# A change to a kernel

A Trainium2 kernel in raw Bass. Each change is traced through the code before it is run; then its result is given, and at the end why.

## The inputs

From the reference program:

~~~python
D_MODEL = 1024
BATCH = 1
SEQ = 512
DEPTH = 1
DEC_BATCH = 1
DEC_SEQ = 32
PAST_LEN = 512
CHUNK = 64
Q_BLOCK = 128
EPS = 1e-6
NEG = -1e30
H_A = 8
DK_A = 64
DV_A = 2 * DK_A
H_B = 8
DK_B = 64
DV_B = 64
N_BUCKETS = 32
MAX_DIST = 128
N_BRANCH = 2
N_KEYS = 128
N_EXPERTS = N_KEYS * N_KEYS
PEER_HEADS = 8
PEER_TOPK = 16
D_QUERY = 256
PEER_BLOCK = 256
QA_W = H_A * 2 * DK_A
KA_W = H_A * 2 * DK_A
VA_W = H_A * DV_A
QB_W = H_B * DK_B
KB_W = H_B * DK_B
VB_W = H_B * DV_B
F_W = H_B
G_W = N_BRANCH * D_MODEL
PROJ_WIDTH = QA_W + KA_W + VA_W + QB_W + KB_W + VB_W + F_W + G_W
kernel_name = "diff_fox_peer_streaming_encoder_step"
_drawn_inputs = setup_inputs
def setup_inputs(seed: int = 0) -> dict:
    key = jax.random.key(seed)
    ks = jax.random.split(key, 26)
    f32 = jnp.float32
    def nrm(k, shape, scale):
        return jax.random.normal(k, shape, f32) * scale
    return {
        "x_prompt": nrm(ks[0], (BATCH, SEQ, D_MODEL), 1.0),
        "x_sample": nrm(ks[1], (DEC_BATCH, DEC_SEQ, D_MODEL), 1.0),
        "cache_a_k": nrm(ks[2], (DEPTH, DEC_BATCH, PAST_LEN, H_A, 2, DK_A), 1.0),
        "cache_a_v": nrm(ks[3], (DEPTH, DEC_BATCH, PAST_LEN, H_A, DV_A), 1.0),
        "cache_b_k": nrm(ks[4], (DEPTH, DEC_BATCH, PAST_LEN, H_B, DK_B), 1.0),
        "cache_b_v": nrm(ks[5], (DEPTH, DEC_BATCH, PAST_LEN, H_B, DV_B), 1.0),
        "cache_b_logf": jax.nn.log_sigmoid(3.0 + nrm(ks[6], (DEPTH, DEC_BATCH, PAST_LEN, H_B), 0.5)),
        "rel_bias": nrm(ks[7], (N_BUCKETS, H_A), 0.5),
        "w_in": nrm(ks[8], (DEPTH, D_MODEL, PROJ_WIDTH), D_MODEL ** -0.5),
        "b_f": 3.0 + nrm(ks[9], (DEPTH, H_B), 0.5),
        "lam_q1": nrm(ks[10], (DEPTH, DK_A), 0.1),
        "lam_k1": nrm(ks[11], (DEPTH, DK_A), 0.1),
        "lam_q2": nrm(ks[12], (DEPTH, DK_A), 0.1),
        "lam_k2": nrm(ks[13], (DEPTH, DK_A), 0.1),
        "subln_g": 1.0 + nrm(ks[14], (DEPTH, DV_A), 0.05),
        "w_pa": nrm(ks[15], (DEPTH, VA_W, D_MODEL), VA_W ** -0.5),
        "w_pb": nrm(ks[16], (DEPTH, VB_W, D_MODEL), VB_W ** -0.5),
        "w_o": nrm(ks[17], (DEPTH, D_MODEL, D_MODEL), D_MODEL ** -0.5),
        "norm1_g": 1.0 + nrm(ks[18], (DEPTH, D_MODEL), 0.05),
        "norm2_g": 1.0 + nrm(ks[19], (DEPTH, D_MODEL), 0.05),
        "peer_wq": nrm(ks[20], (DEPTH, D_MODEL, PEER_HEADS * D_QUERY), D_MODEL ** -0.5),
        "peer_subkeys": nrm(ks[21], (DEPTH, PEER_HEADS, 2, N_KEYS, D_QUERY // 2), (D_QUERY // 2) ** -0.5),
        "peer_u": nrm(ks[22], (DEPTH, N_EXPERTS, D_MODEL), D_MODEL ** -0.5),
        "peer_v": nrm(ks[23], (DEPTH, N_EXPERTS, D_MODEL), PEER_HEADS ** -0.5),
        "final_g": 1.0 + nrm(ks[24], (D_MODEL,), 0.05),
    }
def setup_inputs(seed=0):
    import zlib
    import numpy as np
    out = dict(_drawn_inputs(seed))
    spreads = {}
    factors = {'cache_b_logf': 4.621, 'lam_q1': 6.36}
    for name, (base, spread) in spreads.items():
        noise = np.random.default_rng([zlib.crc32(name.encode()), seed]).standard_normal(out[name].shape)
        drawn = base * np.exp(spread * noise) if base else spread * noise
        out[name] = __import__('jax').numpy.asarray(drawn.astype(out[name].dtype))
    for name, factor in factors.items():
        out[name] = (out[name] * factor).astype(out[name].dtype)
    return out
~~~

## The kernel

This version passes the check below. Parts that the changes do not touch are left out, as marked.

~~~python
import math
from contextlib import ExitStack
import concourse.bass as bass
import numpy as np
from concourse import mybir
F32 = mybir.dt.float32
I32 = mybir.dt.int32
U32 = mybir.dt.uint32
ALU = mybir.AluOpType
ACT = mybir.ActivationFunctionType
AX = mybir.AxisListType
P = 128
D = 1024
KT = D // P
SEQ = 512
DEC = 32
PAST = 512
NTOK = SEQ + DEC
TILES = 5
HEADS = 8
# ... lines 21 to 29 left out
TOPK = 16
WIDE_ROWS = 4
PAIRS = WIDE_ROWS * TOPK + (TOPK - WIDE_ROWS) * WIDE_ROWS
SLOTS = HEADS * TOPK
N_KEYS = 128
PC = 16
CW = 256
WBUFS = 3
RING = 8
BLOCK = 4
HALF = BLOCK // 2
DIAGS = 9
STAGES = 3
# ... lines 43 to 48 left out
TOPS = [(t, half) for t in range(TILES) for half in range(2 if t in SPLIT or t == JOINT else 1)]
# ... lines 50 to 70 left out
ZSTAGES = 4
# ... lines 72 to 74 left out
def rows_of(t):
    return P if t < TILES - 1 else DEC
# ... lines 77 to 80 left out
STEPS = [[v] for v in range(8)] + [[v, v + 1] for v in range(8, 16, 2)]
ATTEND, NORM_O, TURN_O = 1, 1 + len(STEPS) + 2, 2 + len(STEPS) + 2
# ... lines 83 to 90 left out
PACKS = 4
S_NORM, S_TURN = 1 + PACKS + 1, 2 + PACKS + 1
# ... lines 93 to 97 left out
def weight_items(event):
    what, i, p = event
    if what == "project":
        return [("z", p - 1) if p else ("f", 0)]
    if what != "front":
# ... lines 103 to 108 left out
        return [("q", p - QPROJ)]
    return [("sk", 0)] if p == SCORE else []
def weight_of(event):
    what, i, p = event
    if what == "project":
        return 11.5 if i == 1 else 4.6
    if i == 2 and (YPROJ <= p < NORM_X or QPROJ <= p < SCORE):
        return 4.5 if p < OPROJ else 3.0 if p < NORM_X else 2.7
# ... lines 117 to 123 stand in the diff
        return 4.4
    if p == 0:
        return 4.0
    if ATTEND <= p < NORM_O:
        return 5.0
    if p >= TOP:
        return 4.0 if i in SPLIT else 6.0
    if OPROJ <= p < NORM_X or QPROJ <= p < SCORE:
        return 1.8
    return 4.0 if p in (NORM_O, TURN_O, NORM_X, TURN_X) else 3.5
def wait_of(p):
    if ATTEND <= p < NORM_O or p >= TOP:
        return 5.0 if p < TOP else 4.0
    return 3.0 if p in (NORM_O, TURN_O, NORM_X, TURN_X) else 1.0
# ... lines 138 to 147 left out
def make_plan():
    plan = [("norm_h", 0, 0), ("turn_h", 0, 0), ("lambdas", 0, 0)]
    for i in range(HEADS):
        plan += [("project", 0, GROUP_ITEMS[i]), ("toeplitz", i, 0)]
    behind = {0: [("bias", 0, 0)], 1: [("norm_h", 1, 0), ("load_x", 2, 0)], 6: [("turn_h", 1, 0), ("mask", 0, 0)]}
    for n, i in enumerate(GROUP_ITEMS[HEADS:]):
        plan += [("project", 0, i)] + behind.get(n, [])
    gates, queries, keys = ([("project", g, i) for i in items]
                            for g, items in ((2, GATE_ITEMS), (4, QUERY_ITEMS), (1, KEY_ITEMS[:EARLY])))
    beside_front = {NORM_O: queries[:1], NORM_X: queries[1:2],
# ... lines 158 to 161 left out
    for n, part in enumerate(spread(gates, lambda e: 1.0, NORM_O)):
# ... lines 163 to 165 left out
    for p in range(PIECES):
        plan += [("front", 0, p)] + beside_front.get(p, [])
    for t in range(JOINT):
        ahead = [("project", 1, i) for i in KEY_ITEMS[EARLY:]] if t == 0 else []
        if t == 1:
            ahead = [("project", KEPT_Q, i) for i in QUERY_ITEMS] + [("project", KEPT, i) for i in GATE_ITEMS]
        ahead += [("front", t + 1, p) for p in range(YPROJ)]
        if t + 1 == JOINT:
            ahead += [("sample", TILES - 1, p) for p in range(S_TURN + 1)]
        ahead += [("front", t + 1, p) for p in range(YPROJ, PIECES)]
        late = OPENING if t else 0
        parts = [[]] * late + spread(ahead, weight_of, SLOTS // HALF - FINISHED - late)
        if t == 0:
            plan.append(parts[0].pop(0))
        for b in range(SLOTS // HALF):
# ... lines 181 to 188 left out
    for b in range(SLOTS // HALF):
# ... lines 190 to 194 left out
        if 26 <= b < 26 + 3 * 11 and b % 3 == 2:
            plan.append(("sample_top", TILES - 1, (b - 26) // 3))
        if b == 6:
            plan.append(("pack", TILES - 1, 0))
    for b in range(SLOTS // 4 // HALF):
        plan.append(("experts", TILES - 1, b))
        if b == CLOSED:
            plan.append(("finish", JOINT, 0))
    return plan + [("finish", TILES - 1, 0)]
# ... lines 204 to 213 left out
UNITS, SAVES, SAVED_BY = {}, {}, []
_n = 0
for _what, _g, _i in PLAN:
    if _what == "project":
# ... lines 218 to 222 left out
def landed_counts():
    count, out = [0] * WBUFS, []
    for n, _ in enumerate(WEIGHTS):
        count[n % WBUFS] += 16
        out.append(count[n % WBUFS])
    return out
LANDED = landed_counts()
def beside():
    out, stage, at = {}, "attend", None
    last = max(n for n, event in enumerate(PLAN) if event[0] == "front")
    for n, (what, i, p) in enumerate(PLAN):
        if what == "experts":
            at = (i, p)
            out[at] = "opening" if i and p < OPENING else stage if n < last else "nothing"
# ... lines 237 to 243 stand in the diff
                stage = "turn"
            out[at] = stage
# ... lines 246 to 257 stand in the diff
ADDERS = adder_counts()
def maker_counts():
    counts, out, stage = {"scalar": 0, "vector": 0}, [], beside()
    for s, (adder, n) in enumerate(ADDERS):
        who = "scalar" if stage[s // SLOTS, s % SLOTS // HALF] == "route" else "vector"
        counts[who] += adder == "tensor"
        out.append((who, counts[who]))
    return out
MAKERS = maker_counts()
def v_adds(who, s):
    return max([count for name, count in ADDERS[:s] if name == who], default=0)
# ... lines 269 to 387 left out
def build(nc, d):
    with ExitStack() as ctx:
        def sb(name, shape, dt=F32):
            return ctx.enter_context(nc.sbuf_tensor(name, shape, dt))
        def sem(name):
            return ctx.enter_context(nc.semaphore(name))
# ... lines 394 to 405 left out
        xb = sb("xb", [P, 2, D])
        spread_g = sb("spread_g", [P, 2, P])
        ident = sb("ident", [P, P])
# ... lines 409 to 419 left out
        vsum = sb("vsum", [P, D])
# ... lines 421 to 424 left out
        stage = sb("stage", [P, STAGES, BLOCK], I32)
# ... lines 426 to 435 left out
        sstat = sb("sstat", [P, 16])
# ... lines 437 to 443 left out
        most = max(cols_of_group(g) for g in range(len(GROUPS)))
# ... lines 445 to 476 left out
        acc = psum("acc", 1024)
        w_landed = [sem(f"w_landed{i}") for i in range(WBUFS)]
        w_used = sem("w_used")
        x_landed = [sem(f"x_landed{t}") for t in range(TILES)]
# ... lines 481 to 549 left out
        row_landed = [sem(f"row_landed{r}") for r in range(RING)]
        seeded = sem("seeded")
        dotted = sem("dotted")
        gelued = sem("gelued")
        coef_set = sem("coef_set")
        gel_weighed = sem("gel_weighed")
        diag_scaled = sem("diag_scaled")
        v_added = sem("v_added")
        v_added_dve = sem("v_added_dve")
# ... lines 559 to 565 stand in the diff
        logf_saved = sem("logf_saved")
        skew = nc.dram_tensor("skew", (HEADS, P * (REL + 1)), F32, kind="Internal").ap()
        zt_all = [nc.dram_tensor(f"zt{t}", (P, 28, rows_of(t)), F32, kind="Internal").ap() for t in (0, TILES - 1)]
        zt_mid = nc.dram_tensor("zt_mid", (TILES - 2, P, 28, P), F32, kind="Internal").ap()
        h_kept = nc.dram_tensor("h_kept", (P, KT, n2), F32, kind="Internal").ap()
        zt_joint = nc.dram_tensor("zt_joint", (P, 16, WIDE), F32, kind="Internal").ap()
        zt = [zt_all[0]] + [zt_mid[t] for t in range(TILES - 2)] + [zt_all[1]]
        z_first = {"qa": 0, "qb": 8, "g": 12}
# ... lines 574 to 589 left out
        def banks(t):
            return ps + ([acc[:, 0:512], acc[:, 512:1024]] if t == 0 else pz)
# ... lines 592 to 615 left out
        def slots_of(t):
            return SLOTS if t < 4 else SLOTS // 4
        @block.sync
        def _(sp):
# ... lines 620 to 653 left out
            for n, (kind, piece) in enumerate(WEIGHTS):
# ... lines 655 to 660 left out
                if n == WBUFS:
                    sp.dma_start(va[64:96, TILES - 1, :], d["norm2_g"].broadcast_to([32, D])).then_inc(rows_landed, 16)
# ... lines 663 to 675 left out
        def _(pool):
            nc.gpsimd.memset(ident[:, :], 0.0).then_inc(zeroed, 1)
# ... lines 678 to 695 left out
            def gather(k, a, slot, waits):
                for who, value in waits:
                    pool.wait_ge(who, value)
                if waits:
                    pool.sem_inc(slot_free, 1)
# ... lines 701 to 703 left out
                ).then_inc(row_landed[slot], 16)
            def experts(t, b, h):
# ... lines 706 to 714 left out
                if h == 0:
                    if q >= STAGES:
                        pool.wait_ge(dotted, s0 - BLOCK * (STAGES - 1))
# ... lines 718 to 720 left out
                for k in range(HALF * h, HALF * h + HALF):
                    s = s0 + k
                    waits = []
                    if s >= RING:
                        who, count = ADDERS[s - RING]
                        waits = [(dotted, s - RING + 1), (adders[who], count)]
                    gather(k, a, s % RING, waits)
# ... lines 728 to 731 left out
        def _(act):
            steps = [0]
            def step(ins):
                steps[0] += 1
                ins.then_inc(act_step, 1)
                act.wait_ge(act_step, steps[0])
# ... lines 738 to 742 left out
            def rms_root_(rows, a, b):
                norms[0] += 1
                act.wait_ge(ssq_mean, norms[0])
                nc.scalar.activation(sstat[rows, a:b], sst[rows, a:b], ACT.Sqrt).then_inc(rms_root, 1)
# ... lines 747 to 784 left out
            def keep_h(_, __):
                act.wait_ge(h_stored, 8 * TILES)
# ... lines 787 to 790 left out
            def project(g, i):
# ... lines 792 to 799 left out
                for m, unit in enumerate(units_of(g, i)):
                    z = UNITS[g, i] + m
                    bank = pz[z % 2]
# ... lines 803 to 818 left out
                    else:
# ... lines 820 to 824 left out
                        else:
                            b, turn = (SAVES[g, i] + m) % ZSTAGES, (SAVES[g, i] + m) // ZSTAGES
# ... lines 827 to 834 left out
                    if kind in z_first:
# ... lines 836 to 844 left out
                        else:
                            act.dma_start(zt_mid[1:3, :, k0, :].rearrange("t p q -> p t q"),
                                          dst[:, 0, 0:2 * P].rearrange("p (t q) -> p t q", q=P)).then_inc(z_saved[b], 16)
                            act.dma_start(zt[TILES - 1][:, k0, :], dst[:, 0, 2 * P:n]).then_inc(z_saved[b], 16)
# ... lines 849 to 855 left out
            def attend(t, s):
# ... lines 857 to 871 left out
            def sample(p):
# ... lines 873 to 903 left out
            def turn_o(t, j):
                nq = rows_of(t)
                bank = po if j == 1 else pt
# ... lines 907 to 913 left out
            def front(t, p):
# ... lines 915 to 925 left out
                elif p == TURN_O:
# ... lines 927 to 932 left out
                    act.dma_start(xb[0:nq, t % 2, :], x_rows(t)).then_inc(xres_landed, 16)
                    turn_o(t, 1)
                    turn_o(t, 2)
                elif p == NORM_X:
# ... lines 937 to 939 left out
                    rms_sum(xb[0:nq, t % 2, :], x2[0:nq, :], slice(0, nq), 0)
# ... lines 941 to 945 left out
                elif p == TURN_X:
                    for half, bank in enumerate((pt, po)):
                        act.wait_ge(xb_turned, 2 * t + half + 1)
                        nc.scalar.activation(fa(t).xbT[:, 4 * half:4 * half + 4, 0:nq],
                                             bank[:, 0:4 * nq].rearrange("p (k q) -> p k q", k=4), ACT.Copy
# ... lines 951 to 960 left out
                elif p == SCORE:
# ... lines 962 to 967 left out
                    if t == JOINT:
                        act.wait_ge(sc_mm, 4 * t + 5)
                        nc.scalar.activation(tops[TILES - 1, 0].sc, pt[:, 0:512].rearrange("p (k q) -> p k q", k=4), ACT.Copy
# ... lines 971 to 974 left out
            def pack_sample():
                t = TILES - 1
                act.wait_ge(xb_ready, t + 1)
                act.wait_ge(y_saved, 16 * (t - 1))
                for q in range(4):
                    act.dma_start(xb[DEC * q:DEC * q + DEC, t % 2, :], xbs).then_inc(packed, 16)
# ... lines 981 to 984 left out
            def sample_top(i):
                if i == 10:
                    a = tops[TILES - 1, 0]
                    act.wait_ge(g_shift, turn_of(TILES - 1) + 1)
                    nc.scalar.activation(a.gex, a.gsh, ACT.Exp).then_inc(g_exp, 1)
            def gelu(slot, count):
                act.wait_ge(dotted, count)
                nc.scalar.activation(gel[:, slot:slot + 1], dots[:, slot:slot + 1], ACT.Gelu).then_inc(gelued, 1)
            def make_diag(t, s):
                slot, j, n = s % RING, s % SLOTS, ADDERS[s][1]
                made = MAKERS[s][1]
                act.wait_ge(gelued, s + 1)
                nc.scalar.activation(gelw[:, slot:slot + 1], gel[:, slot:slot + 1], ACT.Copy,
                                     scale=gw[:, t % 2, j:j + 1]).then_inc(gel_weighed, 1)
                if n > DIAGS:
                    act.wait_ge(v_added, n - DIAGS)
                act.wait_ge(gel_weighed, made)
                nc.scalar.activation(diag[:, (n - 1) % DIAGS, :], ident[:, :], ACT.Copy,
                                     scale=gelw[:, slot:slot + 1]).then_inc(diag_scaled, 1)
            def experts(t, b, h):
                s0 = SLOTS * t + BLOCK * b + HALF * h
                for s in range(s0, s0 + HALF):
                    gelu(s % RING, s + 1)
                for s in range(s0, s0 + HALF):
                    if ADDERS[s][0] == "tensor" and MAKERS[s][0] == "scalar":
# ... lines 1010 to 1020 stand in the diff
            load_x(1, 0)
            act_stages = {"toeplitz": toeplitz, "bias": load_bias, "lambdas": lambdas, "load_x": load_x, "norm_h": norm_h, "turn_h": turn_h, "project": project, "front": front, "keep_h": keep_h, "load_h": load_h, "late_top": late_top}
            for what, t, p in PLAN:
                if what == "experts":
                    experts(t, p // 2, p % 2)
                elif what in act_stages:
                    act_stages[what](t, p)
                elif what == "sample":
                    sample(p)
                elif what == "sample_top":
                    sample_top(p)
                elif what == "pack":
                    pack_sample()
                elif what == "finish":
# ... lines 1035 to 1037 left out
            act.wait_ge(y_saved, 16 * TILES)
        @block.tensor
        def _(pe):
# ... lines 1041 to 1047 left out
            def spread_row(nq, row):
                for c, bank in enumerate((pt, po)):
                    last = nc.tensor.matmul(bank[0:nq, 0:512], spread_g[64:128, row, 0:nq],
                                            va[64:128, TILES - 1, c * 512:(c + 1) * 512], start=True, stop=True)
# ... lines 1052 to 1060 left out
            def turn_h(t, _):
# ... lines 1062 to 1068 left out
                for half, bank in enumerate((pt, po)):
                    for k in range(4):
                        f = 4 * half + k
                        last = nc.tensor.transpose(bank[:, k * r:(k + 1) * r], xin[0:r, t % 2, f * P:(f + 1) * P],
                                                   ident[0:r, 0:r])
                    last.then_inc(h_turned, 1)
            def project(g, i):
# ... lines 1076 to 1085 left out
                for m, unit in enumerate(units_of(g, i)):
                    z = UNITS[g, i] + m
                    bank = pz[z % 2]
                    if z >= 2:
                        pe.wait_ge(z_stored, z - 1)
                    for j, x in enumerate(unit):
                        if g > 1:
# ... lines 1093 to 1097 left out
                            for src, cols, to in parts:
                                for k in range(KT):
                                    last = nc.tensor.matmul(bank[:, to], wb[:, k, x * P:(x + 1) * P], src[:, k, cols],
                                                            start=(k == 0), stop=(k == KT - 1))
                            continue
                        for k in range(KT):
                            if kind in ("va", "vb"):
                                r = rows_of(x)
                                out, left, right = bank[0:r, j * CW:(j + 1) * CW], hT[g][:, k, h_cols(x)], wb[:, k, :]
                            else:
                                w = 16 if kind == "f" else P
                                left = wb.rearrange("p k c -> p (k c)")[:, 16 * k:16 * k + 16] if kind == "f" else wb[:, k, x * P:x * P + w]
                                out, right = bank[0:w, j * n:(j + 1) * n], hT[g][:, k, :]
# ... lines 1111 to 1113 left out
                pe.sem_inc(w_used, 1)
            def attend(t, step_):
                nq, nk = rows_of(t), keys_of(t)
                cols = slice(0, nq)
                if step_ == 0:
                    if t:
                        pe.wait_ge(sc_stored, 4 * t)
                    pe.wait_ge(z_stored, UNITS[group_of(t) if t < 2 else KEPT, CHUNKS])
                    pe.wait_ge(h_stored, 8 * 2)
                    pe.wait_ge(bias_ready, 1)
# ... lines 1124 to 1130 stand in the diff
                    for n in pair:
                        h, m = (n // 2, n % 2) if n < 16 else ((n - 16) // 2, n % 2)
                        half = slice(64 * m, 64 * m + 64)
                        q, kk = (q_of(t)[:, 0:8, :], kaT) if n < 16 else (q_of(t)[:, 8:12, :], kbT)
                        nc.tensor.matmul(score_bank(t, n)[0:nq, 0:nk], q[half, h, cols], kk[half, h, 0:nk],
                                         start=True, stop=False)
                def biases(pair):
                    if pair[0] >= 16:
# ... lines 1139 to 1144 left out
                def add_bias(n):
                    s = score_bank(t, n)
                    h = n // 2
                    if n < 16:
                        if t == 0:
                            last = nc.tensor.matmul(s[0:nq, 0:P], ident[0:nq, 0:nq], bias[0:nq, h, P:2 * P],
                                                    start=False, stop=True)
                        else:
                            last = nc.tensor.matmul(s[0:nq, nk - 2 * P:nk], ident[0:nq, 0:nq], bias[0:nq, h, :],
                                                    start=False, stop=True)
                    else:
                        last = nc.tensor.matmul(s[0:nq, nk - nq:nk], ident[:, 0:nq], causal[:, 0:nq],
# ... lines 1157 to 1159 left out
                def turn(u):
# ... lines 1161 to 1168 left out
                    for j in tiles:
                        last = nc.tensor.transpose(pt[:, j * nq:(j + 1) * nq], p[0:nq, j * P:(j + 1) * P],
                                                   ident[0:nq, 0:nq])
# ... lines 1172 to 1192 left out
                if before:
                    turn(before[0])
                if todo:
                    biases(todo)
                if len(before) > 1:
                    turn(before[1])
                for i in range(len(before)):
                    pv(before[i], i == 1)
            def sample(p):
# ... lines 1202 to 1223 left out
                def biases(step_):
                    at = [(i, slice(DEC * i, DEC * i + DEC)) for i in range(4)]
# ... lines 1226 to 1250 left out
                def turn(u):
# ... lines 1252 to 1263 left out
                    nc.tensor.transpose(sample_tail(u)[0:DEC, 3 * P:4 * P], src[:, PAST:NTOK], ident[:, :]).then_inc(turned, 1)
# ... lines 1265 to 1302 left out
            def front(t, p):
# ... lines 1304 to 1314 left out
                elif YPROJ <= p < OPROJ:
# ... lines 1316 to 1329 left out
                    pe.sem_inc(w_used, 1)
# ... lines 1331 to 1338 left out
                    pe.sem_inc(w_used, 1)
                elif OPROJ <= p < NORM_X:
# ... lines 1341 to 1353 left out
                    pe.sem_inc(w_used, 1)
                elif p == NORM_X:
                    if t == 0:
                        pe.wait_ge(h_stored, 8 * TILES)
                    pe.wait_ge(rows_landed, 32)
                    spread_row(nq, 0).then_inc(g2_spread, 1)
                elif p == TURN_X:
                    pe.wait_ge(xb_ready, t + (2 if t == JOINT else 1))
                    for half, bank in enumerate((pt, po)):
                        for k in range(4):
                            f = 4 * half + k
                            last = nc.tensor.transpose(bank[:, k * nq:(k + 1) * nq],
                                                       xb[0:nq, t % 2, f * P:(f + 1) * P], ident[0:nq, 0:nq])
                        last.then_inc(xb_turned, 1)
                    if t == JOINT:
                        for f in range(KT):
                            last = nc.tensor.transpose(banks(t)[0][:, f * DEC:(f + 1) * DEC], xbs[:, f * P:(f + 1) * P],
                                                       ident[xs_rows, xs_rows])
                        last.then_inc(xb_turned, 1)
                elif QPROJ <= p < SCORE:
# ... lines 1374 to 1386 left out
                    pe.sem_inc(w_used, 1)
                elif p == SCORE:
# ... lines 1389 to 1403 left out
                    pe.sem_inc(w_used, 1)
            def seed(t):
                nq = rows_of(t)
                if t:
                    pe.wait_ge(acc_read, t)
                else:
                    pe.wait_ge(sc_stored, 4)
                rows, row = (xs_rows, xs) if t > JOINT else (slice(0, P), x2[:, :])
                for c in range(2):
                    last = nc.tensor.matmul(acc[0:nq, c * 512:(c + 1) * 512], ident[rows, rows],
# ... lines 1414 to 1448 stand in the diff
            for what, t, p in PLAN:
                if what in ("experts", "finish") and held and not (what == "finish" and t < TILES - 1):
                    experts(*held)
                    held = None
                if what == "experts":
                    if t == 0 and p == 0:
                        seed(0)
                    held = (t, p // 2, p % 2)
                elif what == "finish" and t < TILES - 1:
                    seed(t + 1)
                elif what == "sample":
# ... lines 1460 to 1462 left out
                    sample(p)
                elif what in pe_stages:
                    if what == "front" and p in (NORM_O, TURN_O, TURN_X) and held:
                        experts(*held)
                        held = None
                    pe_stages[what](t, p)
        @block.vector
        def _(dve):
            steps = [0]
            def step(ins):
                steps[0] += 1
                ins.then_inc(dve_step, 1)
                dve.wait_ge(dve_step, steps[0])
            norms = [0]
            sums = [0]
            def rms_mean(rows, a, b, width, from_act=True):
# ... lines 1479 to 1481 left out
                nc.vector.tensor_scalar(sst[rows, a:b], sst[rows, a:b], 1.0 / width, EPS, ALU.mult, ALU.add
                                        ).then_inc(ssq_mean, 1)
            def rms_invert(rows, a, b):
                norms[0] += 1
                dve.wait_ge(rms_root, norms[0])
                r, t = sstat[rows, a:b], newton[rows, 0:b - a]
                step(nc.vector.reciprocal(r, r))
                step(nc.vector.tensor_tensor(t, r, r, ALU.mult))
                step(nc.vector.tensor_tensor(t, t, sst[rows, a:b], ALU.mult))
                step(nc.vector.tensor_scalar(t, t, -0.5, 1.5, ALU.mult, ALU.add))
                step(nc.vector.tensor_tensor(r, r, t, ALU.mult))
            neglam = lams[:, 5:6]
            def lambdas(_, __):
# ... lines 1495 to 1498 left out
                for j in range(2):
                    a = lamw[:, 2 * j * DKA:(2 * j + 1) * DKA]
                    nc.vector.tensor_tensor_reduce(out=a, in0=a, in1=lamw[:, (2 * j + 1) * DKA:(2 * j + 2) * DKA],
                                                   scale=1.0, scalar=0.0, op0=ALU.mult, op1=ALU.add,
# ... lines 1503 to 1506 left out
                step(nc.vector.tensor_scalar(colsub[:, :], colsub[:, :], 1.0 - LAMBDA_INIT, None, ALU.mult))
# ... lines 1508 to 1510 left out
            def decay_operands(n, src, k0, nq, q0, c0):
                for r in (0, 32):
                    step(nc.vector.tensor_scalar(ckey[r:r + 16, k0:k0 + n], src, decay[:, 0:1], decay[:, 1:2],
                                                 ALU.mult, ALU.add))
                step(nc.vector.tensor_scalar(cqry[:, c0:c0 + nq], src[:, q0:q0 + nq], decay[:, 2:3], decay[:, 3:4],
                                             ALU.mult, ALU.add))
# ... lines 1517 to 1523 left out
            def project(g, i):
# ... lines 1525 to 1541 left out
            def open_attention(t):
# ... lines 1543 to 1553 left out
                for odd in range(2):
                    cq = cqry[:, tile_cols(t)].rearrange("p (o q) -> p o q", o=1).broadcast_to([16, HEADS // 2, nq])
                    pick = decay[:, 4 + 4 * odd:8 + 4 * odd].rearrange("p (h o) -> p h o", o=1).broadcast_to([16, HEADS // 2, nq])
                    nc.vector.tensor_tensor(foxq[32 * odd:32 * odd + 16, :, 0:nq], cq, pick, ALU.mult).then_inc(foxq_ready, 1)
            def attend(t, s, waiting):
# ... lines 1559 to 1575 left out
                for i, u in enumerate(STEPS[s - 2] if s >= 2 else ()):
# ... lines 1577 to 1580 left out
                    nc.vector.tensor_scalar(dst, po[0:nq, DVB * i:DVB * i + dv], rinv[0:nq, r:r + 1],
                                            None, ALU.mult).then_inc(o_stored, 1)
# ... lines 1583 to 1589 left out
            def sample(p):
# ... lines 1591 to 1605 left out
                if u in (1, 2):
                    w = u - 1
                    dve.wait_ge(pv_done, 16 * t + w + 1)
                    nc.vector.tensor_scalar(joint.oaS[:, P * w:P * w + P], po[:, 0:DVA], rinv[:, 2 * w:2 * w + 1], None,
                                            ALU.mult).then_inc(o_stored, 1)
# ... lines 1611 to 1626 left out
                elif p == S_TURN:
                    rms_invert(slice(0, P), 0, 2)
                    oa_h = joint.oaS.rearrange("p (h e) -> p h e", h=2)
                    nc.vector.tensor_tensor(oa_h, oa_h, sstat[:, 0:2].rearrange("p (h o) -> p h o", o=1)
                                            .broadcast_to([P, 2, DVA]), ALU.mult).then_inc(oa_normed, 1)
# ... lines 1632 to 1643 left out
            def add_x(t, c):
                nq = rows_of(t)
                dve.wait_ge(o_mm, 4 * t + c + 1)
                cc = slice(c * CW, (c + 1) * CW)
# ... lines 1648 to 1667 left out
            def top(t, i, half=0):
                par = t % 2
                a, turn = tops[t, half], turn_of(t, half)
# ... lines 1671 to 1727 left out
                else:
# ... lines 1729 to 1732 left out
                    dve.wait_ge(g_exp, turn + 1)
# ... lines 1734 to 1736 left out
                    nc.vector.tensor_tensor(gw[:, par, here].rearrange("p (h s) -> p h s", h=heads), gexp,
                                            sstat[:, part].rearrange("p (h o) -> p h o", o=1)
                                            .broadcast_to([P, heads, TOPK]), ALU.mult).then_inc(route_ready, 1)
            def front(t, p, waiting=None):
                nq = rows_of(t)
                if ATTEND <= p < NORM_O:
                    attend(t, p - ATTEND, waiting)
# ... lines 1744 to 1749 left out
                elif p == TURN_O:
                    rms_invert(slice(0, nq), 0, 8)
                    oa_h = fa(t).oa[0:nq, :].rearrange("p (h e) -> p h e", h=HEADS)
                    nc.vector.tensor_tensor(oa_h, oa_h, sstat[0:nq, 0:8].rearrange("p (h o) -> p h o", o=1)
                                            .broadcast_to([nq, HEADS, DVA]), ALU.mult).then_inc(oa_normed, 1)
# ... lines 1755 to 1764 left out
                elif p == TURN_X:
# ... lines 1766 to 1770 left out
                    for c, bank in enumerate((pt, po)):
                        cc = slice(c * 512, (c + 1) * 512)
                        last = nc.vector.scalar_tensor_tensor(xb[0:nq, t % 2, cc], x2[0:nq, cc], sstat[0:nq, 0:1],
                                                              bank[0:nq, 0:512], ALU.mult, ALU.mult)
                    last.then_inc(xb_ready, 1)
                    if t == JOINT:
                        for c, bank in enumerate((pt, po)):
                            cc = slice(c * 512, (c + 1) * 512)
                            last = nc.vector.scalar_tensor_tensor(xbs[:, cc], xs[:, cc], sstat[xs_rows, 1:2],
                                                                  bank[xs_rows, 0:512], ALU.mult, ALU.mult)
# ... lines 1781 to 1783 left out
            def dot(t, slot, landed):
                dve.wait_ge(row_landed[slot], landed)
                u = ring[:, slot, 0:D]
                nc.vector.tensor_tensor_reduce(out=u, in0=u, in1=xb[:, t % 2, :], scale=1.0, scalar=0.0,
                                               op0=ALU.mult, op1=ALU.add, accum_out=dots[:, slot:slot + 1]
                                               ).then_inc(dotted, 1)
            def weigh(t, slot, parity, g, gelus, adds):
                nq = rows_of(t)
                if adds is not None:
                    dve.wait_ge(v_added, adds)
                dve.wait_ge(gelued, gelus)
                pick = ident if t < TILES - 1 else sel32
                nc.vector.tensor_scalar(diag[:, parity, 0:nq], pick[:, 0:nq], gel[:, slot:slot + 1], g,
                                        ALU.mult, ALU.mult).then_inc(coef_set, 1)
            def add_v(t, slot, turn, g, gelus, coefs, adds):
                dve.wait_ge(gelued, gelus)
                c = coefd[:, turn:turn + 1]
                nc.vector.tensor_scalar(c, gel[:, slot:slot + 1], g, None, ALU.mult).then_inc(coefd_set, 1)
                dve.wait_ge(coefd_set, coefs)
                v = ring[:, slot, D:2 * D]
                if adds is None:
                    if t:
                        dve.wait_ge(summed, t)
                    last = nc.vector.tensor_scalar(vsum[:, :], v, c, None, ALU.mult)
                else:
                    dve.wait_ge(v_added_dve, adds)
                    last = nc.vector.scalar_tensor_tensor(vsum[:, :], v, c, vsum[:, :], ALU.mult, ALU.add)
                last.then_inc(v_added_dve, 1)
            def dots_of(t, b, h):
                for k in range(HALF * h, HALF * h + HALF):
                    s = SLOTS * t + BLOCK * b + k
                    dot(t, s % RING, 16 * (s // RING + 1))
            def weights(t, b, h):
                for k in range(HALF * h, HALF * h + HALF):
                    s = SLOTS * t + BLOCK * b + k
                    who, n = ADDERS[s]
                    weight = gw[:, t % 2, BLOCK * b + k:BLOCK * b + k + 1]
                    if who == "tensor" and MAKERS[s][0] == "vector":
                        weigh(t, s % RING, (n - 1) % DIAGS, weight, s + 1, n - DIAGS if n > DIAGS else None)
                    elif who == "vector":
                        add_v(t, s % RING, n % STAGES, weight, s + 1, n, None if n == v_adds("vector", SLOTS * t) + 1 else n - 1)
            def experts(t, b, h):
                if b == SLOTS // BLOCK // 2 and h == 0 and (t, 1) in TOPS:
                    dve.wait_ge(route_ready, turn_of(t, 1) + 1)
                if b == 0 and h == 0:
                    dve.wait_ge(route_ready, turn_of(t) + 1)
                    if t == TILES - 1:
                        dve.wait_ge(packed, 16 * 4)
                dots_of(t, b, h)
            def finish(t):
                nq = rows_of(t)
# ... lines 1835 to 1848 stand in the diff
                if what == "experts":
                    experts(t, p // 2, p % 2)
                    waiting = (t, p // 2, p % 2)
                    coming = PLAN[n + 1]
                    if coming[0] != "front" or not ATTEND <= coming[2] < NORM_O:
                        weights(*waiting)
                        waiting = None
                elif what == "front":
                    front(t, p, waiting)
                    waiting = None
                elif what == "sample":
                    sample(p)
                elif what == "late_top":
                    top(t, p, 1)
                elif what == "sample_top":
                    top(t, p)
                elif what in dve_stages:
                    dve_stages[what](t, p)
                elif what == "finish":
# ... lines 1868 to 1911 left out
~~~

## The check

Each version is built for the chip and then run in the instruction-level simulator with its race detector on. The run must end, and the outputs must be finite and agree with the reference within bounds. A version can fail by a data race, a semaphore race, a deadlock, NaN or inf, wrong values, a read of memory that it has not written, or a refusal by the build. The simulator fills memory that was never written with NaN and refuses most reads of bytes that still belong to an earlier tile. The race detector takes semaphore waits and drains, with what follows from them, as order. Queue order serves between TensorE's matmuls and transposes, except in the row-tile case below; on another engine it does not order a compute instruction's write after an earlier compute instruction's read, whatever the distance. It also counts as data races, when nothing orders them, two engines on one PSUM bank and 32-partition quadrant, reads included; two matmuls from different row tiles of one tiling mode into one bank and quadrant; and two Pool instructions in which different Q7 cores both read or both write the same 16 partitions, the cores being counted from each operand's start partition. A wait on an engine's compute instruction covers its earlier compute instructions. Most reads of SBUF or PSUM bytes last written under another tensor's name are refused, padding included.

## Change 1, to the kernel above

~~~diff
--- before.py
+++ after.py
@@ -117,7 +117,7 @@
     if i == 2 and ATTEND <= p < NORM_O:
         return 4.4
     if i == JOINT or what == "sample":
-        return 1.0
+        return 1.3 if what == "front" and ATTEND <= p < NORM_O else 1.0
     if i == 1 and (YPROJ <= p < NORM_X or QPROJ <= p < SCORE):
         return 5.0 if p < OPROJ else 3.5 if p < NORM_X else 3.0
     if i == 1 and ATTEND <= p < NORM_O:
@@ -237,7 +237,7 @@
         elif at and what == "project":
             out[at] = stage = "project"
         elif at and what == "sample":
-            out[at] = stage = "turn" if p >= S_NORM else "sample"
+            out[at] = stage = "turn" if p >= S_NORM else "attend"
         elif at and what == "front":
             stage = "attend" if p < NORM_O else "route" if p >= TOP else "project"
             if p in (NORM_O, TURN_O, NORM_X, TURN_X):
@@ -246,12 +246,13 @@
             if p == PIECES - 1:
                 stage = "nothing"
     return out
-ON_VECTOR = {"sample": (0, 1, 3, 4, 6), "project": (0, 1, 2, 3, 4, 5, 6, 7), "attend": (1, 3, 6), "route": (), "turn": (), "nothing": (1, 4, 6),
+ON_VECTOR = {"project": (0, 1, 2, 3, 4, 5, 6, 7), "attend": (1, 3, 6), "route": (), "turn": (), "nothing": (1, 4, 6),
              "opening": (0, 1, 2, 3, 4, 5, 6, 7)}
+ROWS = SLOTS * (TILES - 1) + SLOTS // 4
 def adder_counts():
     counts, out, stage = {"tensor": 0, "vector": 0}, [], beside()
-    for s in range(SLOTS * (TILES - 1) + SLOTS // 4):
-        who = "vector" if s % 8 in ON_VECTOR[stage[s // SLOTS, s % SLOTS // HALF]] else "tensor"
+    for s in range(ROWS):
+        who = "vector" if s % 8 in ON_VECTOR[stage[s // SLOTS, s % SLOTS // HALF]] and s < ROWS - HALF else "tensor"
         counts[who] += 1
         out.append((who, counts[who]))
     return out
@@ -559,7 +560,6 @@
         coefd_set = sem("coefd_set")
         adders = {"tensor": v_added, "vector": v_added_dve}
         acc_read = sem("acc_read")
-        y_ready = sem("y_ready")
         summed = sem("summed")
         y_saved = sem("y_saved")
         kv_saved = sem("kv_saved")
@@ -1010,11 +1010,13 @@
                         make_diag(t, s)
             def finish(t):
                 nq = rows_of(t)
+                if t == TILES - 1:
+                    step(nc.scalar.activation(sstat[0:nq, 15:16], ident[0:nq, 0:1], ACT.Sqrt))
                 act.wait_ge(summed, t + 1)
                 act.wait_ge(dotted, SLOTS * t + slots_of(t))
                 rms_sum(xb[0:nq, t % 2, :], acc[0:nq, :], slice(0, nq), 8)
                 rms_root_(slice(0, nq), 8, 9)
-                act.wait_ge(y_ready, t + 1)
+                act.wait_ge(acc_read, t + 1)
                 out = d["o_y"][P * t:P * t + nq, :]
                 act.dma_start(out, xb[0:nq, t % 2, :]).then_inc(y_saved, 16)
             load_x(0, 0)
@@ -1124,7 +1126,7 @@
                     pe.wait_ge(q_landed, 16 * (t + 1))
                     pe.wait_ge(foxq_ready, 2 * t + 2)
                     if t >= 2:
-                        pe.wait_ge(y_ready, t - 1)
+                        pe.wait_ge(acc_read, t - 1)
                 def scores(pair):
                     if pair[-1] >= 4:
                         pe.wait_ge(exped, 24 * t + pair[-1] - 3)
@@ -1414,35 +1416,42 @@
                                             row[:, c * 512:(c + 1) * 512], start=True, stop=False,
                                             skip_group_check=True)
                 last.then_inc(seeded, 1)
-            def add_v(t, slot, parity, maker, count):
+            def add_v(t, slot, parity, maker, count, ends=False):
                 nq = rows_of(t)
                 pe.wait_ge(diag_scaled if maker == "scalar" else coef_set, count)
                 for c in range(2):
                     last = nc.tensor.matmul(acc[0:nq, c * 512:(c + 1) * 512], diag[:, parity, 0:nq],
                                             ring[:, slot, D + c * 512:D + (c + 1) * 512],
-                                            start=False, stop=False, skip_group_check=True)
+                                            start=False, stop=ends, skip_group_check=True)
                 last.then_inc(v_added, 1)
+                if ends:
+                    pe.wait_ge(v_added, count)
+                    pe.sem_inc(summed, 1)
             def close(t):
                 nq = rows_of(t)
                 pick = ident if t < TILES - 1 else sel32
                 pe.wait_ge(v_added_dve, v_adds("vector", SLOTS * t + slots_of(t)))
                 for c in range(2):
                     last = nc.tensor.matmul(acc[0:nq, c * 512:(c + 1) * 512], pick[:, 0:nq],
-                                            vsum[:, c * 512:(c + 1) * 512], start=False, stop=True,
+                                            vsum[:, c * 512:(c + 1) * 512], start=False, stop=t < TILES - 1,
                                             skip_group_check=True)
-                last.then_inc(summed, 1)
+                if t < TILES - 1:
+                    last.then_inc(summed, 1)
                 coming = min(t + 1, JOINT)
                 pe.wait_ge(xbT_stored, 2 * coming + 2)
                 if coming == JOINT:
                     pe.wait_ge(sc_stored, 4 * JOINT + 5)
                 spread_row(nq, 1).then_inc(gf_spread, 1)
             def experts(t, b, h):
+                ends = b == slots_of(t) // BLOCK - 1 and h
+                if ends and t == TILES - 1:
+                    close(t)
                 for k in range(HALF * h, HALF * h + HALF):
                     s = SLOTS * t + BLOCK * b + k
                     who, n = ADDERS[s]
                     if who == "tensor":
-                        add_v(t, s % RING, (n - 1) % DIAGS, *MAKERS[s])
-                if b == slots_of(t) // BLOCK - 1 and h:
+                        add_v(t, s % RING, (n - 1) % DIAGS, *MAKERS[s], ends=s == ROWS - 1)
+                if ends and t < TILES - 1:
                     close(t)
             pe_stages = {"toeplitz": toeplitz, "turn_h": turn_h, "project": project, "front": front}
             held = None
@@ -1835,14 +1844,12 @@
                 rms_mean(slice(0, nq), 8, 9, D)
                 rms_invert(slice(0, nq), 8, 9)
                 dve.wait_ge(summed, t + 1)
-                nc.vector.tensor_scalar(xb[0:nq, t % 2, :], acc[0:nq, :], sstat[0:nq, 8:9], None, ALU.mult
-                                        ).then_inc(acc_read, 1)
-                dve.wait_ge(acc_read, t + 1)
                 dve.wait_ge(gf_spread, t + 1)
                 for c, bank in enumerate((pt, po)):
                     cc = slice(c * 512, (c + 1) * 512)
-                    last = nc.vector.tensor_tensor(xb[0:nq, t % 2, cc], xb[0:nq, t % 2, cc], bank[0:nq, 0:512], ALU.mult)
-                last.then_inc(y_ready, 1)
+                    last = nc.vector.scalar_tensor_tensor(xb[0:nq, t % 2, cc], acc[0:nq, cc], sstat[0:nq, 8:9],
+                                                          bank[0:nq, 0:512], ALU.mult, ALU.mult)
+                last.then_inc(acc_read, 1)
             dve_stages = {"lambdas": lambdas, "mask": mask_bias, "norm_h": norm_h, "turn_h": turn_h, "project": project}
             waiting = None
             for n, (what, t, p) in enumerate(PLAN):
~~~

### Trace

**Step 1. Hunks in order.**
- `weight_of`: 1.3 instead of 1.0 for attention pieces of front `JOINT`. This moves plan positions.
- `beside`: sample pieces are labelled "attend" instead of "sample".
- `ON_VECTOR` loses "sample". `ROWS` is new. The last `HALF` = 2 rows are forced to "tensor".
- Semaphore `y_ready` is removed.
- ACT `finish`: an extra Sqrt into `sstat[0:nq, 15:16]` for the last tile, and the store waits on `acc_read` instead of `y_ready`.
- PE `attend`: waits on `acc_read` instead of `y_ready`.
- PE `add_v`, `close`, `experts`: for the last tile, `close` runs before the last half block, and the last `add_v` raises `summed` through a wait and `pe.sem_inc`.
- DVE `finish`: two operations become one `scalar_tensor_tensor` per half over `acc` and `pt`/`po`, and `acc_read` moves to the last of them.

**Step 2. Sizes.** SLOTS = 8 * 16 = 128 and TILES = 5, so `ROWS` = 128*4 + 32 = 544. This equals the old range. The last tile covers rows 512 to 543 in 8 blocks of 4, or 16 half blocks. Rows 542 and 543 are now always "tensor". `s == ROWS - 1` is row 543, which is a tensor row, so `ends=True` is reached exactly once.

**Step 3. Does the removed "sample" key leave a lookup failing?** The printed assignment now gives "turn" or "attend", and both are keys. Other printed values are "project", "route", "nothing" and "opening", also keys. The lookup is whole in the printed lines.

**Step 4. `y_ready` replaced by `acc_read`.** Its old printed waits were the ACT store (t + 1) and PE attend (t - 1); both now name `acc_read`. `last.then_inc(acc_read, 1)` sits on the second half of `finish`, so one increment per tile remains, and it now comes after the reads of `acc`, `pt` and `po` and the write of `xb`. Waiting on it covers the earlier half as well. The `seed(t+1)` wait `acc_read >= t + 1` is now later but not circular: DVE `finish(t)` needs `summed` and `gf_spread`, and for t < 4 `close(t)` raises both before that seed.

**Step 5. Is the early `close(4)` safe on `pt`/`po` and `vsum`?** At b = 7, h = 1, `close(4)` waits `v_added_dve >= v_adds("vector", 544)`. Rows 542 and 543 do not add to that count, so DVE can reach it without the last half block: no cycle. The spread into `pt` and `po` must follow `finish(3)`'s reads of them. `seed(4)` earlier on PE waited `acc_read >= 4`, which is raised after those reads. That wait orders it.

**Step 6. Is the new ACT Sqrt a collision on `sstat` column 15?** DVE's `top` reads `sstat[:, part]`; the definition of `part` is left out. Before `finish(4)`, ACT ran `gelu` with `dotted` up to 544, and the last dots stand after the sample tops on DVE, so those reads are covered. Column 15 of the new write is not read by the printed finish code, which uses column 8. `ident` was filled long before. This access is ordered.

**Step 7. Is the new `scalar_tensor_tensor` legal?** Its tensors are `acc[0:nq, cc]`, from `psum("acc", 1024)`, and `bank[0:nq, 0:512]`, from `pt` or `po`, which PE matmuls write. Both are in PSUM. The Trainium skill's PSUM page says that a VectorE instruction may take at most one tensor input from PSUM, and that with two the second is read as zeros with no error. The scalar is in SBUF and does not count. The removed pair took only one PSUM tensor per instruction. On the chip this would zero y. The page reports no refusal, and whether the simulator gives zeros cannot be told from the printed lines. This is a real suspicion for wrong values or a refusal.

**Step 8. The last `add_v`: what does `count` mean?** The call is `add_v(t, s % RING, (n - 1) % DIAGS, *MAKERS[s], ends=s == ROWS - 1)`, so `maker, count = MAKERS[s]`. It is first used in `pe.wait_ge(diag_scaled if maker == "scalar" else coef_set, count)`, where it is a maker count. Then comes `pe.wait_ge(v_added, count)`. But `v_added` counts every tensor add, and its value after row 543 is `ADDERS[543][1]` = n.

**Step 9. Are count and n equal at row 543?** `maker_counts` splits the tensor rows: "scalar" when the stage is "route", otherwise "vector". So n = scalar total + vector total. Row 543 comes after the last front piece, so its stage is "nothing" and its maker is "vector". Thus count = n - (number of route rows). `ON_VECTOR["route"]` is empty, so every such row is a tensor row made by ACT. Front pieces with p >= TOP of tiles 1 to 3 are spread between expert half blocks in `make_plan`, and `make_diag` exists for these rows. With R route rows, count = n - R; one half block alone makes R = 2.

**Step 10. Does something else hold until the last matmuls finish?** For row 543 DVE `weigh` waits `v_added >= n - 9`, so PE can get past `coef_set` with only n - 9 proven. With R of 6 or more, the `v_added` wait is met before the two last matmuls even start. With a smaller R above zero, it still does not cover row 543's own matmuls, since n - R < n. Then `pe.sem_inc(summed, 1)` follows. The PSUM page says a trailing sequencer increment is not a completion signal, since the sequencer waits only for dispatch. So `summed` can reach 5 with the matmuls into `acc` in flight.

**Step 11. Who reads then?** ACT `finish(4)` waits `summed >= 5` and `dotted >= 544`. `dotted` concerns DVE dots, not PE. It then runs `rms_sum(..., acc[0:32, :], ...)`, reading both `acc` banks in quadrant 0 while PE writes `acc[0:32, 0:512]` and `acc[0:32, 512:1024]`. No printed wait on `v_added` at n reaches ACT. DVE's later read of `acc` waits on the same `summed`. Formerly `last.then_inc(summed, 1)` in `close` sat on the matmul itself.

**Step 12. Weighing.** The unordered ACT read of `acc` against the last PE matmuls follows from printed counts and is met before the outputs are compared. The two-PSUM operand would show as wrong values at comparison, or as a refusal if the builder checks it, which no line shows. The forecast is a data race on `acc` in the last tile's finish, with the double PSUM read as the second risk.

Verdict before the run: it fails with a data race (chance of passing: 9 in 100).

### Result

The version was refused by the build.

~~~text
AssertionError: scalar_tensor_tensor: in0 and in1 cannot both be in PSUM; an instruction reads at most one non-scalar input from PSUM (copy one to SBUF first)
  line 1908, in kernel: build(nc, d)
  line 1478, in build: @block.vector
  line 1875, in _: finish(t)
  line 1850, in finish: last = nc.vector.scalar_tensor_tensor(xb[0:nq, t % 2, cc], acc[0:nq, cc], sstat[0:nq, 8:9],
~~~

## Trying a fix

Step 7 found it: in0 is `acc[0:nq, cc]` and in1 is `bank[0:nq, 0:512]`, both in PSUM. Copying the gain row into `xb` first keeps the fused multiply. Steps 8 to 10 found the maker count in `wait_ge(v_added, count)`; `ADDERS[-1][1]` is the adder count.

~~~diff
--- before.py
+++ after.py
@@ -1426,5 +1426,5 @@
                 last.then_inc(v_added, 1)
                 if ends:
-                    pe.wait_ge(v_added, count)
+                    pe.wait_ge(v_added, ADDERS[-1][1])
                     pe.sem_inc(summed, 1)
             def close(t):
@@ -1843,11 +1843,14 @@
                 nq = rows_of(t)
                 rms_mean(slice(0, nq), 8, 9, D)
-                rms_invert(slice(0, nq), 8, 9)
-                dve.wait_ge(summed, t + 1)
                 dve.wait_ge(gf_spread, t + 1)
                 for c, bank in enumerate((pt, po)):
                     cc = slice(c * 512, (c + 1) * 512)
+                    step(nc.vector.tensor_copy(xb[0:nq, t % 2, cc], bank[0:nq, 0:512]))
+                rms_invert(slice(0, nq), 8, 9)
+                dve.wait_ge(summed, t + 1)
+                for c in range(2):
+                    cc = slice(c * 512, (c + 1) * 512)
                     last = nc.vector.scalar_tensor_tensor(xb[0:nq, t % 2, cc], acc[0:nq, cc], sstat[0:nq, 8:9],
-                                                          bank[0:nq, 0:512], ALU.mult, ALU.mult)
+                                                          xb[0:nq, t % 2, cc], ALU.mult, ALU.mult)
                 last.then_inc(acc_read, 1)
             dve_stages = {"lambdas": lambdas, "mask": mask_bias, "norm_h": norm_h, "turn_h": turn_h, "project": project}
~~~

Each multiply now reads one PSUM tensor, and `step` orders the copies before it. The `summed` increment waits for row 543's own matmuls. The copies overwrite `xb` after `rms_mean`, whose left-out lines likely wait for the ACT sum that also writes `xb`; if they do not, a race follows. No new cycle appears, since `gf_spread` never depends on `finish(t)`. The moved plan positions remain the other risk. Chance of passing: 80 in 100.

The patched version passed the check.

The run confirms that the refusal is gone and that the copies into `xb` are ordered; the forecast guessed the latter from left-out lines of `rms_mean`. The patch cures the fault for the check and keeps the fused multiply. It also adds two copies to each `finish`, and `rms_invert` now comes after the wait for `gf_spread` and those copies. The `ADDERS[-1][1]` edit was not tested alone, and the patched version was not run on a chip.

## Why change 1 failed

The rule that decides the case is the Trainium skill's limit, on its PSUM page, of one PSUM tensor input per VectorE instruction. The builder enforces it as each instruction is emitted, so no schedule plays a part. Before the change, `tensor_scalar` moved the scaled `acc` into `xb` in SBUF, and `tensor_tensor` then took only `bank` from PSUM.

On a chip. The build refuses this version, so no program exists and nothing reaches a chip.

The trace in hindsight. Step 7 had the right operands and the right rule, and then left them as "a real suspicion for wrong values or a refusal". Step 12 ranked the operand pair second, on the ground that no line shows a builder check. That ranking was false: the pair sits in every `finish`, and a refusal comes before any run. `psum("acc", 1024)`, the matmuls into `pt` and `po` and the PSUM page's sentence showed that the instruction broke a rule whatever the schedule. Only the message shows that the builder checks it.

Step 12's ground that the race is "met before the outputs are compared" holds only for a version that is built and run. Its forecast of a data race was false.

Steps 8 to 11 name a second fault, the maker count in the wait on `v_added`. The patched version removes it: the wait before `pe.sem_inc(summed, 1)` now names the count that row 543's own matmuls reach. Whether the race detector would have reported the old count was not tested, because the failing version never ran and the patch mended both places at once.

To carry over. When two VectorE instructions are fused into one, list the memory of every tensor input of the fused instruction: two from PSUM are refused by the build, and that comes before any race in the same change.
